# A change to a kernel

A Trainium2 kernel in Tile. Each change is traced through the code before it is run; then its result is given, and at the end why.

## The inputs

From the reference program:

~~~python
D_MODEL = 1024
BATCH = 1
SEQ = 2048
DEPTH = 1
DEC_BATCH = 8
DEC_SEQ = 1
PAST_LEN = 16384
PAGE_SIZE = 128
D_MIX = D_MODEL
D_RET = D_MIX // 2
D_LRU = D_MIX - D_RET
N_RET_HEADS = 4
RET_HEAD_DIM = D_RET // N_RET_HEADS
N_LRU_BLOCKS = 8
LRU_BLOCK = D_LRU // N_LRU_BLOCKS
CONV_LRU = 4
CONV_FFN = 3
D_FF = ((8 * D_MODEL // 3 + 127) // 128) * 128
CHUNK = 128
ROPE_BASE = 10000.0
LRU_C = 8.0
EPS = 1e-6
N_MOD = 6
D_PROJ = 4 * D_RET + 2 * D_LRU
kernel_name = "hybrid_retention_rglru_convffn_step"
_drawn_inputs = setup_inputs
def setup_inputs(seed: int = 0) -> dict:
    key = jax.random.key(seed)
    ks = jax.random.split(key, 40)
    f32 = jnp.float32
    nrm = lambda k, shape, s: jax.random.normal(k, shape, f32) * s
    L = DEPTH
    u = jax.random.uniform(ks[20], (L, D_LRU), f32, 0.9, 0.999)
    sa = u ** (1.0 / LRU_C)
    lam = jnp.log(sa) - jnp.log1p(-sa)
    return {
        "x_prompt": nrm(ks[0], (BATCH, SEQ, D_MODEL), 1.0),
        "x_sample": nrm(ks[1], (DEC_BATCH, DEC_SEQ, D_MODEL), 1.0),
        "c_prompt": nrm(ks[2], (BATCH, D_MODEL), 1.0),
        "c_sample": nrm(ks[3], (DEC_BATCH, D_MODEL), 1.0),
        "state_ret": nrm(ks[4], (L, DEC_BATCH, N_RET_HEADS, RET_HEAD_DIM, RET_HEAD_DIM), 0.5),
        "state_lru_h": nrm(ks[5], (L, DEC_BATCH, D_LRU), 0.5),
        "state_lru_conv": nrm(ks[6], (L, DEC_BATCH, CONV_LRU - 1, D_LRU), 1.0),
        "state_ffn_conv": nrm(ks[7], (L, DEC_BATCH, CONV_FFN - 1, D_FF), 1.0),
        "w_ada": nrm(ks[8], (L, D_MODEL, N_MOD * D_MODEL), 0.3 * D_MODEL ** -0.5),
        "b_ada": nrm(ks[9], (L, N_MOD * D_MODEL), 0.02),
        "g_mix": 1.0 + nrm(ks[10], (L, D_MODEL), 0.02),
        "w_in": nrm(ks[11], (L, D_MODEL, D_PROJ), D_MODEL ** -0.5),
        "conv_lru_w": nrm(ks[12], (L, CONV_LRU, D_LRU), CONV_LRU ** -0.5),
        "conv_lru_b": nrm(ks[13], (L, D_LRU), 0.02),
        "w_r": nrm(ks[14], (L, N_LRU_BLOCKS, LRU_BLOCK, LRU_BLOCK), LRU_BLOCK ** -0.5),
        "b_r": nrm(ks[15], (L, D_LRU), 0.02),
        "w_i": nrm(ks[16], (L, N_LRU_BLOCKS, LRU_BLOCK, LRU_BLOCK), LRU_BLOCK ** -0.5),
        "b_i": nrm(ks[17], (L, D_LRU), 0.02),
        "lam": lam,
        "w_out": nrm(ks[18], (L, D_MIX, D_MODEL), D_MIX ** -0.5),
        "g_ffn": 1.0 + nrm(ks[19], (L, D_MODEL), 0.02),
        "w_up_conv": nrm(ks[21], (L, D_MODEL, D_FF), D_MODEL ** -0.5),
        "w_up_gate": nrm(ks[22], (L, D_MODEL, D_FF), D_MODEL ** -0.5),
        "conv_ffn_w": nrm(ks[23], (L, CONV_FFN, D_FF), CONV_FFN ** -0.5),
        "conv_ffn_b": nrm(ks[24], (L, D_FF), 0.02),
        "w_down": nrm(ks[25], (L, D_FF, D_MODEL), D_FF ** -0.5),
        "g_final": 1.0 + nrm(ks[26], (D_MODEL,), 0.02),
    }
def setup_inputs(seed=0):
    import zlib
    import numpy as np
    out = dict(_drawn_inputs(seed))
    spreads = {}
    factors = {'b_r': 8.0, 'b_i': 7.631, 'g_ffn': 2.688, 'conv_ffn_b': 8.0, 'g_final': 2.789}
    for name, (base, spread) in spreads.items():
        noise = np.random.default_rng([zlib.crc32(name.encode()), seed]).standard_normal(out[name].shape)
        drawn = base * np.exp(spread * noise) if base else spread * noise
        out[name] = __import__('jax').numpy.asarray(drawn.astype(out[name].dtype))
    for name, factor in factors.items():
        out[name] = (out[name] * factor).astype(out[name].dtype)
    return out
~~~

## The kernel

This version passes the check below. Parts that the changes do not touch are left out, as marked.

~~~python
import math
from contextlib import ExitStack
import numpy as np
import concourse.bass as bass
import concourse.tile as tile
from concourse import mybir
from concourse._compat import with_exitstack
F32 = mybir.dt.float32
F32R = mybir.dt.float32r
BF16 = mybir.dt.bfloat16
AF = mybir.ActivationFunctionType
ALU = mybir.AluOpType
P = 128
D = 1024
KC = D // P
SEQ = 2048
NB = 8
PAST = 16384
H = 4
DFF = 2816
NFT = DFF // P
EPS = 1e-6
SCALE = P ** -0.5
LOOK, RAWS, RING = 4, 7, 8
HOW = "vmvmvmvm"
RATE = 0.25
WIDE, HASTE = 9, 200
SPLIT = (2, 5)
FIRST = 4
PM = 3
LAGB, LAG = 1, 2
GROUPS = [
# ... lines 33 to 36 left out
TMAX = max(n + s for _, n, s, _ in GROUPS)
BMAX = max(b - a for _, _, _, e in GROUPS for a, b in zip(e, e[1:]))
NCOL = SEQ + NB
LOG_G = np.log((1.0 - 2.0 ** (-5.0 - np.arange(H))).astype(np.float32)).astype(np.float64)
GAM = [float(np.exp(v)) for v in LOG_G]
PRODUCTS = {"P1": ("A11", "b11", "x", True), "P5": ("S1", "t1", "z", True), "P6": ("S2", "t2", "x", False),
            "P2": ("A12", "b21", "y", True), "P7": ("S3", "t3", "x", False), "P3": ("S4", "b22", "z", False),
            "P4": ("A22", "t4", "x", False)}
LEFT = {v[0] for v in PRODUCTS.values()}
def chunks_of(gi):
    _, n, _, edges = GROUPS[gi]
    ends = [min(e, n) for e in edges]
    return [(c, min(P, e - c)) for s, e in zip(ends, ends[1:]) for c in range(s, e, P)]
WIDTHS = sorted({w for gi in range(len(GROUPS)) for _, w in chunks_of(gi)}, reverse=True)
C_ID, C_TRI, C_MS, C_EP, C_QM, C_SP, C_KD = 0, 128, 256, 260, 264, 280, 292
NCST = C_KD + H * len(WIDTHS)
# ... lines 53 to 75 left out
def hybrid_step(ctx: ExitStack, tc: tile.TileContext, I, O):
    nc = tc.nc
    V, S, G, T = nc.vector, nc.scalar, nc.gpsimd, nc.tensor
    con = ctx.enter_context(tc.tile_pool(name="con", bufs=1))
    rp = ctx.enter_context(tc.tile_pool(name="r", bufs=3))
    wp = ctx.enter_context(tc.tile_pool(name="w", bufs=RING))
    xp = ctx.enter_context(tc.tile_pool(name="x", bufs=9))
    fp = ctx.enter_context(tc.tile_pool(name="f", bufs=12))
    tp = ctx.enter_context(tc.tile_pool(name="t", bufs=10))
    sp = ctx.enter_context(tc.tile_pool(name="s", bufs=3))
    dp = ctx.enter_context(tc.tile_pool(name="d", bufs=1, space=bass.MemoryType.DRAM))
    pm = ctx.enter_context(tc.tile_pool(name="pm", bufs=PM, space=bass.MemoryType.PSUM))
    pt = ctx.enter_context(tc.tile_pool(name="pt", bufs=8 - PM, space=bass.MemoryType.PSUM))
    def ctile(cols, name, dt=F32):
        return con.tile([P, cols], dt, tag=name, name=name)
    def ttile(name):
        return tp.tile([P, BMAX + 4], F32, tag="t", name=name)
    def psm(name):
        return pm.tile([P, 512], F32, tag="m", name=name)
    def pst(name):
        return pt.tile([P, 512], F32, tag="t", name=name)
    def slot(name, dt=F32):
        return xp.tile([P, 4, TMAX], dt, tag="x", name=name)
    def raw(name):
        return rp.tile([P, 1024], F32, tag="r", name=name)
    def rtiny(name):
        return sp.tile([P, P], F32R, tag="wide", name=name, bufs=WIDE)
    def tiny(cols, name):
        if cols == P:
            return sp.tile([P, P], F32, tag="wide", name=name, bufs=WIDE)
        return sp.tile([P, cols], F32, tag=name, name=name, bufs=1 if cols > 32 or name[:3] == "sp_" else None)
    def rows(src, pat, **kw):
        return src.rearrange(pat, **kw)
    crow = tiny(P, "c_rows")
    nc.sync.dma_start(out=crow[0:8, :], in_=rows(I["c_prompt"], "b (k c) -> (b k) c", c=P))
    nc.sync.dma_start(out=crow[8:72, :], in_=rows(I["c_sample"], "b (k c) -> (b k) c", c=P))
    cst = ctile(NCST, "cst")
    S.dma_start(out=cst, in_=I["cst"])
# ... lines 114 to 141 left out
    def load_rows_dma(i, t_, queue):
        r = 0
        for ap, n in stage[i]:
            queue.dma_start(out=t_[r:r + n, :], in_=ap)
            r += n
        return t_
    def load_rows(i, t_):
        col = sum(n for g in stage[:i] for _, n in g)
        r = sum(n for _, n in stage[i])
        q = pst("rows_ps")
        T.transpose(q[:, 0:r], t_[0:r, :], ident[0:r, 0:r])
        S.activation(out=vec[:, col:col + r], in_=q[:, 0:r], func=AF.Copy)
# ... lines 154 to 173 left out
        d_ = tiny(4, "sp_d")
        V.tensor_scalar(out=d_, in0=t_, scalar1=1.0, scalar2=None, op0=ALU.add)
        V.reciprocal(d_, d_)
        V.tensor_scalar(out=t_, in0=t_, scalar1=-1.0, scalar2=1.0, op0=ALU.mult, op1=ALU.add)
        V.tensor_tensor(out=t_, in0=t_, in1=d_, op=ALU.mult)
        for _ in range(4):
            V.tensor_tensor(out=t_, in0=t_, in1=t_, op=ALU.mult)
        V.tensor_scalar(out=d_, in0=t_, scalar1=2.0, scalar2=None, op0=ALU.add)
        V.reciprocal(d_, d_)
        V.tensor_tensor(out=t_, in0=t_, in1=d_, op=ALU.mult)
        w2_ = tiny(4, "sp_w")
        V.tensor_tensor(out=w2_, in0=t_, in1=t_, op=ALU.mult)
        V.memset(d_, 1.0 / 17.0)
        for n in (15, 13, 11, 9, 7, 5, 3, 1):
            V.tensor_tensor(out=d_, in0=d_, in1=w2_, op=ALU.mult)
            V.tensor_scalar(out=d_, in0=d_, scalar1=1.0 / n, scalar2=None, op0=ALU.add)
        V.tensor_tensor(out=d_, in0=d_, in1=t_, op=ALU.mult)
        V.tensor_scalar(out=y_, in0=lam, scalar1=-1.0, scalar2=0.0, op0=ALU.mult, op1=ALU.max)
        V.scalar_tensor_tensor(out=y_, in0=d_, scalar=2.0, in1=y_, op0=ALU.mult, op1=ALU.add)
        V.tensor_scalar(out=sp2, in0=y_, scalar1=2.0, scalar2=None, op0=ALU.mult)
    wri = ctile(8 * P, "wri")
    G.memset(wri, 0.0)
    wriv = wri.rearrange("p (g t c) -> p g t c", g=2, t=4)
    for gi, nm in enumerate(("w_r", "w_i")):
        src = I[nm][0].rearrange("(t u) d e -> u d t e", u=2)
        for u in range(2):
            nc.gpsimd.dma_start(out=wriv[64 * u:64 * u + 64, gi, :, 64 * u:64 * u + 64], in_=src[u])
    for i in range(1, len(stage)):
        if i % 2:
            two = ttile("rows")
        vrows.append(load_rows_dma(i, two[:, P * ((i - 1) % 2):P * ((i - 1) % 2) + P], nc.gpsimd))
    oc = ctile(300, "oc")
    V.memset(oc, 0.0)
    o_h = oc[:, 0:4]
    o_lc = oc[:, 4:16].rearrange("p (k t) -> p k t", t=4)
    o_hs = oc[:, 16:48].rearrange("p (b t) -> p b t", t=4)
    o_ls = oc[:, 48:80].rearrange("p (b t) -> p b t", t=4)
    o_fp = oc[:, 80:124].rearrange("p (j t) -> p j t", t=NFT)
    o_fs = oc[:, 124:300].rearrange("p (b t) -> p b t", t=NFT)
    mod = ctile(48 * 9, "mod")
    modv = mod.rearrange("p (j k b) -> p j k b", k=KC, b=9)
    units = {}
    split = {}
    once = set()
    pairs = {}
    def block():
        return wp.tile([P, 1024], F32R, tag="blk", name="wb")
    def rtile(name):
        return wp.tile([P, 512], F32, tag="raw", name=name, bufs=RAWS)
    def load_rows_of(kind, a, c):
        r_ = rtile("wr")
        nc.sync.dma_start(out=r_, in_=I[kind][0, a:a + P, c:c + 512])
        return r_
    def load_cols_of(kind, a, h):
        r_ = rtile("wr")
        nc.sync.dma_start(out=r_.rearrange("p (k c) -> p k c", c=P),
                          in_=I[kind][0, 512 * h:512 * h + 512, a:a + P].rearrange("(k p) c -> p k c", p=P))
        return r_
    def late(key):
        kind, a = key[0], key[1]
        if kind == "w_in":
            t = a // P
            return t % 4 == 3 or t >= 16 and t % 4 == 2 or t < 16 and t % 4 == 0
        return kind == "w_out" and a % 512 >= 2 * P
    def parts(key, w, src=None, lo_on=G):
        if src is None:
            nc.sync.dma_start(out=w.bitcast(F32), in_=split[key])
        else:
            S.activation(out=w[:, 0:512], in_=src, func=AF.Copy)
            lo_on.tensor_tensor(out=w[:, 512:1024], in0=src, in1=w[:, 0:512].bitcast(F32), op=ALU.subtract)
            nm = "_".join(str(v) for v in key)
            if late(key) and key not in once:
                once.add(key)
                return [w[:, 512 * i:512 * i + 512].rearrange("p (k c) -> p k c", c=P) for i in range(2)]
            split[key] = dp.tile([P, 1024], F32, tag=nm, name=nm)
            (nc.gpsimd if lo_on is G else nc.sync).dma_start(out=split[key], in_=w.bitcast(F32))
        return [w[:, 512 * i:512 * i + 512].rearrange("p (k c) -> p k c", c=P) for i in range(2)]
    def fetch(key, r_=None, lo_on=G):
        kind, a = key[0], key[1]
        if kind == "ada01":
            src = I["w_ada"][0, key[2] * P:(key[2] + 1) * P, 0:2 * D].rearrange(
                "p (j c) -> p j c", j=2)[:, :, a * 512:(a + 1) * 512]
            if isinstance(r_, tuple):
                for j in range(2):
                    nc.sync.dma_start(out=r_[j], in_=src[:, j])
            else:
                nc.sync.dma_start(out=r_.rearrange("p (j c) -> p j c", j=2), in_=src)
                r_ = (r_[:, 0:512], r_[:, 512:1024])
            units[key] = [h[:, c:c + 256] for h in r_ for c in (0, 256)]
        elif kind == "w_ada":
            r_ = [load_rows_of(kind, key[2] * P, a * D + 512 * h) for h in range(2)]
            units[key] = [r_[h][:, c:c + 256] for h in range(2) for c in (0, 256)]
        elif kind in ("w_down", "w_out"):
            units[key] = parts(key, block(), None if key in split else load_rows_of(kind, a, 512 * key[2]), lo_on)
        elif kind == "w_in":
            both = []
            for h in range(2):
                r_ = None if key + (h,) in split else load_cols_of(kind, a, h)
                both.append(parts(key + (h,), block(), r_, lo_on))
            units[key] = [(both[k // 4][0][:, k % 4, :], both[k // 4][1][:, k % 4, :]) for k in range(KC)]
        else:
            fetch_operand(key, lo_on)
    def fetch_operand(key, lo_on):
        kind, i, nm = key
        if key in split:
            units[key] = parts(key, block())
            return
        pr = pairs.setdefault((kind, i), {})
        def A(n):
            if n not in pr:
                pr[n] = load_cols_of(kind, P * (2 * i + int(n[1]) - 1), int(n[2]) - 1)
            return pr[n]
        def total(n, x, y, op):
            pr[n] = rtile("ws")
            V.tensor_tensor(out=pr[n], in0=x, in1=y, op=op)
        if nm == "S1":
            total("S1", A("A21"), A("A22"), ALU.add)
            total("S2", pr["S1"], A("A11"), ALU.subtract)
        elif nm == "S2":
            total("S4", A("A12"), pr["S2"], ALU.subtract)
        elif nm == "S3":
            total("S3", A("A11"), A("A21"), ALU.subtract)
        units[key] = parts(key, block(), A(nm) if nm[0] == "A" else pr[nm], lo_on)
        if (i == 1 or i == 2 and kind == "w_up_conv") and nm in ("A11", "A12"):
            del pr[nm]
    def mm3(out, wh, wl, xh, xl, first, last, more=False):
        T.matmul(out, wh, xh, start=first, stop=False, skip_group_check=more)
        T.matmul(out, wh, xl, start=False, stop=False, skip_group_check=more)
        T.matmul(out, wl, xh, start=False, stop=last, skip_group_check=more)
    ada_ps = {}
    def ada_mm(j, k):
        if k == 0:
            ada_ps[j] = pst("ada")
        ada_acc(ada_ps[j], units.pop(("w_ada", j, k)), k)
        if k == KC - 1:
            ada_finish([(j, 0)], ada_ps[j])
    def ada_first(u, k):
        if k == 0:
            ada_ps[u] = pst("ada")
        ada_acc(ada_ps[u], units.pop(("ada01", u, k)), k)
        if k == KC - 1:
            ada_finish([(0, 4 * u), (1, 4 * u)], ada_ps[u])
    def ada_acc(ps, quarters, k):
        for i, w in enumerate(quarters):
            T.matmul(ps[32 * i:32 * i + 32, 0:256], cT[:, 32 * k:32 * k + 32], w,
                     start=(k == 0), stop=(k == KC - 1))
    def ada_finish(parts, ps):
        sb = rp.tile([P, 256], F32, tag="junk", name="ada_sb", bufs=1)
# ... lines 322 to 325 left out
        qv = q[:, 0:256].rearrange("p (h i b) -> p i h b", h=2, i=4)
        ni = 4 // len(parts)
        for n, (j, k0) in enumerate(parts):
            nk = 2 * ni
# ... lines 330 to 338 left out
    def advance(lst):
        while lst:
            try:
                next(lst[0])
                return True
            except StopIteration:
                lst.pop(0)
        return False
    def urgent(gen, offset=HASTE):
        while True:
            with tc.high_priority(offset=offset):
                try:
                    next(gen)
                except StopIteration:
                    return
            yield
    def drain(*lists):
        for lst in lists:
            while advance(lst):
                pass
    Sret = [None] * H
    fs = ctile(64, "fs")
    fsv = fs.rearrange("p (k b) -> p k b", b=NB)
    def fsplit(src, n, name, home=None):
        if home is not None:
            hi, lo = home
        else:
            hi = fp.tile([P, BMAX], F32R, tag="f", name=name + "h")
            lo = fp.tile([P, BMAX], F32R, tag="f", name=name + "l")
        S.activation(out=hi[:, 0:n], in_=src, func=AF.Copy)
        G.tensor_tensor(out=lo[:, 0:n], in0=src, in1=hi[:, 0:n].bitcast(F32), op=ALU.subtract)
        return hi[:, 0:n], lo[:, 0:n]
    def onorm(o, w, on, eps):
        st6 = tiny(6, "bst")
        V.bn_stats(st6[0:w, :], o)
        mv = tiny(2, "bmv")
        V.bn_aggr(mv[0:w, :], st6[0:w, :])
        rs = tiny(2, "brs")
        G.tensor_scalar(out=rs[0:w, 0:1], in0=mv[0:w, 1:2], scalar1=1.0, scalar2=eps,
                        op0=ALU.mult, op1=ALU.add)
        G.tensor_tensor(out=rs[0:w, 1:2], in0=rs[0:w, 0:1], in1=mhalf[0:w, 0:1], op=ALU.pow)
        V.tensor_scalar(out=on, in0=o, scalar1=mv[0:w, 0:1], scalar2=rs[0:w, 1:2],
                        op0=ALU.subtract, op1=ALU.mult)
    class Group:
        def __init__(g, gi):
            g.gi = gi
            g.tok0, g.ntok, g.ns, edges = GROUPS[gi]
            g.TC = g.ntok + g.ns
            g.blocks = list(zip(edges, edges[1:]))
            g.chunks = chunks_of(gi)
            g.pieces = [(c, min(P, g.TC - c)) for c in range(0, g.TC, P)]
            g.heads, g.mixt, g.r1, g.lru = {}, {}, {}, {}
            g.xt, g.rope, g.mix, g.flast = {}, None, None, None
            g.started, g.sq, g.cv, g.fft, g.up, g.past = set(), {}, {}, {}, {}, {}
            g.last = gi == len(GROUPS) - 1
        def npr(g, b):
            return min(b[1], g.ntok) - b[0]
        def xk(g, k):
            return g.x[k // 4][:, k % 4, :]
        def rows(g, c0, w, xp_, xs_):
            n = min(w, g.ntok - c0)
            out = [(0, n, xp_[0, g.tok0 + c0:g.tok0 + c0 + n, :])]
            return out + ([(n, w - n, xs_[:, 0, :])] if n < w else [])
        def xload_dma(g, i):
            c0, w = g.pieces[i]
            xt = raw("xt")
            for r, n, src in g.rows(c0, w, I["x_prompt"], I["x_sample"]):
                nc.sync.dma_start(out=xt[r:r + n, :], in_=src)
            return xt
        def xload(g):
            g.x = [slot("x") for _ in range(2)]
            for i, (c0, w) in enumerate(g.pieces):
                xt = g.xt.pop(i) if i in g.xt else g.xload_dma(i)
                if i not in g.r1:
                    g.xstat(i, w, xt)
# ... lines 414 to 424 left out
        def xstats(g):
            for i, (_, w) in enumerate(g.pieces):
                g.xstat(i, w, g.xload_dma(i))
                yield
        def xstat(g, i, w, xt):
            ss = tiny(4, "ss")
            for u in range(2):
                junk = rp.tile([P, 512], BF16, tag="junk", name="junk", bufs=1)
                S.activation(out=junk[0:w, :], in_=xt[0:w, u * 512:(u + 1) * 512], func=AF.Square,
                             accum_out=ss[0:w, u:u + 1])
            V.tensor_tensor(out=ss[0:w, 2:3], in0=ss[0:w, 0:1], in1=ss[0:w, 1:2], op=ALU.add)
            V.tensor_scalar(out=ss[0:w, 3:4], in0=ss[0:w, 2:3], scalar1=1.0 / D, scalar2=EPS,
                            op0=ALU.mult, op1=ALU.add)
            r_ = sp.tile([P, 1], F32, tag="r1", name="r1", bufs=8)
            G.tensor_tensor(out=r_[0:w, :], in0=ss[0:w, 3:4], in1=mhalf[0:w, 0:1], op=ALU.pow)
            g.r1[i] = r_
        def rope_load(g, b):
            if g.rope is None:
                g.rope = slot("rope")[:, 0:2, :]
            nc.sync.dma_start(out=g.rope[:, :, b[0]:b[1]],
                              in_=I["rope"][:, :, g.tok0 + b[0]:g.tok0 + b[1]].rearrange("a p t -> p a t"))
        def hstart(g):
            g.halloc()
            g.rope_load((0, g.TC))
            yield
        def halloc(g):
            g.hh, g.hl = [[slot(n, F32R) for _ in range(2)] for n in ("hh", "hl")]
        def norm1(g, b, how):
            bc = pst("bc") if g.gi else psm("bc")
            for i, (c0, w) in enumerate(g.pieces):
                a0, a1 = max(c0, b[0]), min(c0 + w, b[1])
                if a0 < a1:
                    dg = tiny(P, "dg")
                    V.tensor_scalar(out=dg[0:w, 0:a1 - a0], in0=ident[0:w, a0 - c0:a1 - c0],
                                    scalar1=g.r1[i][0:w, 0:1], scalar2=None, op0=ALU.mult)
                    T.matmul(bc[:, a0 - b[0]:a1 - b[0]], ones[0:w, :], dg[0:w, 0:a1 - a0],
                             start=True, stop=True)
            yield
            yield from g.hnorm(b, bc, 1, 0, how)
# ... lines 464 to 493 left out
        def proj(g, unit, b):
            n = b[1] - b[0]
            q = psm("proj")
            for k in range(KC):
                mm3(q[:, 0:n], *unit[k], g.hh[k // 4][:, k % 4, b[0]:b[1]], g.hl[k // 4][:, k % 4, b[0]:b[1]],
                    k == 0, k == KC - 1)
            return q[:, 0:n]
        def head_item(g, p, j, b):
            n = b[1] - b[0]
            q = g.proj(units["w_in", 512 * j + P * p], b)
            if j == 0 and b == g.blocks[0]:
                drain(soon)
                g.heads[p] = slot("head")
            dst = g.heads[p][:, j, b[0]:b[1]]
            if j < 2:
                tb = ttile("rotb")
                co, si = g.rope[:, 0, b[0]:b[1]], g.rope[:, 1, b[0]:b[1]]
                V.tensor_tensor(out=dst, in0=q, in1=co, op=ALU.mult)
                V.tensor_tensor(out=tb[0:64, 0:n], in0=q[64:128], in1=si[64:128], op=ALU.mult)
                V.tensor_tensor(out=tb[64:128, 0:n], in0=q[0:64], in1=si[0:64], op=ALU.mult)
                G.tensor_tensor(out=dst, in0=dst, in1=tb[:, 0:n], op=ALU.add)
            elif j == 2:
                S.activation(out=dst, in_=q, func=AF.Copy)
            else:
                S.activation(out=dst, in_=q, func=AF.Tanh, scale=0.5)
                V.scalar_tensor_tensor(out=dst, in0=dst, scalar=1.0, in1=q, op0=ALU.add, op1=ALU.mult)
        def ret(g, p):
            hd = g.heads[p]
            Q, K_, V_, SG = (hd[:, j, :] for j in range(4))
# ... lines 523 to 537 left out
            def part_b(c0, w, o):
                s = slice(c0, c0 + w)
                kt, vt, sT = last[c0]
                first = Sret[p] is None
                T.matmul(o[0:w, 0:P], sT[0:w, 0:w], vt[0:w], start=True, stop=first)
                if not first:
                    T.matmul(o[0:w, 0:P], Q[:, s], Sret[p], start=False, stop=True)
                T.matmul(o[:, P:2 * P], kt[0:w], vt[0:w], start=True, stop=True)
                sn = con.tile([P, P], F32, tag="S", name="S", bufs=H + 1)
# ... lines 547 to 555 left out
            def part_c(c0, w, q):
                s = slice(c0, c0 + w)
                T.transpose(q[:, 0:w], last.pop(c0)[0:w, :], ident[0:w, 0:w])
                V.scalar_tensor_tensor(out=SG[:, s], in0=q[:, 0:w], scalar=0.5, in1=SG[:, s],
                                       op0=ALU.mult, op1=ALU.mult)
            nch = len(g.chunks)
            at = 0 if p < H - 1 else nch - 1
            for i in range(nch + LAG):
                if i == at and g.ns:
                    yield from g.ret_samples(p, last)
                q = o = None
# ... lines 567 to 569 left out
                if 0 <= i - LAGB < nch:
                    o = pst("o")
                    part_b(*g.chunks[i - LAGB], o)
                if i == at + LAG and g.ns:
                    q_ = pst("oT")
                    T.transpose(q_[:, 0:P], last.pop(g.ntok), ident)
                    sv = SG[:, g.ntok:g.TC].rearrange("p (h c) -> p c h", h=2)
                    V.scalar_tensor_tensor(
                        out=sv, in0=q_[:, 0:P].rearrange("p (c x) -> p c x", x=32)[:, :, 0:2],
                        scalar=0.5, in1=sv, op0=ALU.mult, op1=ALU.mult)
                if 0 <= i - LAG:
                    part_c(*g.chunks[i - LAG], pst("oT") if q is None else q[:, 384:512])
                    for b in g.blocks:
                        if sum(g.chunks[i - LAG]) == b[0] + g.npr(b):
# ... lines 584 to 586 left out
            if g.last:
                nc.sync.dma_start(out=O["ret_p"][0, 0, p], in_=Sret[p])
        def ret_samples(g, p, last):
            hd = g.heads[p]
            s = slice(g.ntok, g.TC)
            Q, K_, V_ = (hd[:, j, s] for j in range(3))
            sr = raw("sret")
            srv = sr.rearrange("p (b v) -> p b v", v=P)
            nc.sync.dma_start(out=srv, in_=I["state_ret"][0, :, p].rearrange("b k v -> k b v"))
            n3 = 3 * NB
            kv = tiny(2 * n3, "kv3")
            for i, src in enumerate((K_, V_)):
                V.tensor_copy(kv[:, i * n3:(i + 1) * n3].rearrange("p (t b) -> p t b", b=NB),
                              src.unsqueeze(1).to_broadcast([P, 3, NB]))
            q = pst("kvTs")
            T.transpose(q[0:n3, 0:P], kv[:, 0:n3], ident)
# ... lines 603 to 607 left out
            parts = []
            for i, src in enumerate((kt, vt)):
                hi, mix = rtiny("khi")[0:n3], rtiny("kmix")[0:n3]
                m1, m2 = (cst[0:n3, C_SP + 2 * i + c:C_SP + 2 * i + c + 1] for c in range(2))
                S.activation(out=hi, in_=src, func=AF.Copy)
                V.tensor_scalar(out=hi, in0=hi.bitcast(F32), scalar1=m2, scalar2=None, op0=ALU.mult)
                V.scalar_tensor_tensor(out=mix, in0=src, scalar=m1, in1=hi.bitcast(F32),
                                       op0=ALU.mult, op1=ALU.add)
                parts.append(mix)
            vm = rp.tile([P, 1024], F32R, tag="r", name="vm")
            V.tensor_tensor(out=vm[0:n3].rearrange("p (b v) -> p b v", v=P),
# ... lines 619 to 643 left out
            for u in range(2):
                z = pst("outer")
                T.matmul(z, parts[0], vm[0:n3, u * 512:(u + 1) * 512], start=True, stop=True)
                V.scalar_tensor_tensor(out=sr[:, u * 512:(u + 1) * 512], in0=sr[:, u * 512:(u + 1) * 512],
                                       scalar=GAM[p], in1=z, op0=ALU.mult, op1=ALU.add)
            nc.sync.dma_start(out=O["ret_s"][0, :, p].rearrange("b k v -> k b v"), in_=srv)
        def home(g, p, j, b):
            if p < H - 1:
                return None
            if g.mix is None:
                g.mix = slot("mix", F32R)
            return [g.mix[:, j + i, b[0]:b[1]] for i in range(2)]
        def lru_x(g, t, b):
# ... lines 657 to 666 left out
            g.lru[t, b] = None
            soon.append(g.lru_chain(t, b, xl, xc))
        def lru_g(g, t, b):
            n = b[1] - b[0]
            q = g.proj(units["w_in", 2560 + P * t], b)
            while g.lru[t, b] is None:
                advance(soon)
            hs, xc = g.lru.pop((t, b))
            S.activation(out=xc, in_=q, func=AF.Gelu_apprx_tanh)
            V.tensor_tensor(out=xc, in0=xc, in1=hs, op=ALU.mult)
            g.mixt.setdefault(4 + t, {})[b] = fsplit(xc, n, "ml")
        def lru_chain(g, t, b, xl, xc):
# ... lines 679 to 700 left out
            G.tensor_tensor(out=s_, in0=s_, in1=rec, op=ALU.mult)
            if g.gi == 0 and b[0] == 0:
                V.memset(s_[:, 0:1], 0.5)
            G.tensor_tensor(out=ti, in0=ti, in1=s_, op=ALU.mult)
# ... lines 705 to 713 left out
        def down_item(g, keys, parts, jg, b, m):
            np_, n = g.npr(b), b[1] - b[0]
            q = psm("down")
            for i, key in enumerate(keys):
                wh, wl = (v[:, m % 4, :] for v in units[key])
                xh, xl = parts[i][b]
                mm3(q[:, 0:n], wh, wl, xh, xl, i == 0, i == len(keys) - 1)
            xs = g.xk(m)[:, b[0]:b[0] + np_]
            V.scalar_tensor_tensor(out=xs, in0=q[:, 0:np_], scalar=modv[:, jg, m, 0:1], in1=xs,
# ... lines 723 to 729 left out
        def gate_samples(g, jg, u, n):
            t0 = tiny(8 * n, "gs").rearrange("p (k b) -> p k b", b=NB)
            ks = slice(n * u, n * u + n)
            k0 = n * u % 4
            xs = g.x[n * u // 4][:, k0:k0 + n, g.ntok:g.TC]
            V.tensor_tensor(out=t0, in0=fsv[:, ks, :], in1=modv[:, jg, ks, 1:9], op=ALU.mult)
            V.tensor_tensor(out=xs, in0=xs, in1=t0, op=ALU.add)
        def square(g, b, k, last):
            n = b[1] - b[0]
            t0 = ttile("sq")[:, 0:n]
            S.activation(out=t0, in_=g.xk(k)[:, b[0]:b[1]], func=AF.Square)
            sq = g.sq.setdefault(b, [])
            sq.append(t0)
            if 1 < len(sq) and not last:
                V.tensor_tensor(out=sq[0], in0=sq[0], in1=sq.pop(), op=ALU.add)
        def norm2(g, b):
            n = b[1] - b[0]
            acc, sq = g.sq.pop(b)
            bc = pst("bc2")
            z = bc[:, 512 - 16:512]
            pcs = [(i, min(i, n - P), min(P, n - i)) for i in range(0, n, P)]
            for i, (_, r0, _) in enumerate(pcs):
                for a in (acc, sq):
                    T.matmul(z[:, 2 * i:2 * i + 2], a[:, r0:r0 + P], ones[:, 0:2],
                             start=(a is acc), stop=(a is sq))
            ss = tiny(8, "ss2")
            k = len(pcs)
            V.tensor_scalar(out=ss[:, 0:k], in0=z[:, 0:2 * k].rearrange("p (i t) -> p i t", t=2)[:, :, 0],
                            scalar1=1.0 / D, scalar2=EPS, op0=ALU.mult, op1=ALU.add)
# ... lines 759 to 766 left out
        def hi(g, nm, k):
            return g.op[nm][:, k, 0:g.n]
        def lo(g, nm, k):
            return g.op[nm][:, k, BMAX:BMAX + g.n]
        def scaled(g, k, c, n, bc, out):
            V.scalar_tensor_tensor(out=out[:, 0:n], in0=g.xk(k)[:, c:c + n], scalar=modv[:, 4, k, 0:1],
                                   in1=bc[:, 0:n], op0=ALU.mult, op1=ALU.mult)
        def hilo(g, nm, k, src, B=None):
            hi, lo = g.hi(nm, k), g.lo(nm, k)
            if B is None:
                S.activation(out=hi, in_=src, func=AF.Copy)
                V.tensor_tensor(out=lo, in0=src, in1=hi.bitcast(F32), op=ALU.subtract)
            else:
                S.activation(out=hi, in_=src, func=AF.Identity, bias=B)
                V.scalar_tensor_tensor(out=lo, in0=src, scalar=B, in1=hi.bitcast(F32),
                                       op0=ALU.add, op1=ALU.subtract)
        def operands1(g, b, bc):
            g.n = n = b[1] - b[0]
            g.op = {v: slot("op", F32R) for v in ("b11", "b21")}
            g.keep32 = slot("keep")
            for k in range(KC):
                g.scaled(k, b[0], n, bc, g.raw32(k))
                g.hilo("b11" if k < 4 else "b21", k % 4, g.raw32(k), modv[:, 3, k, 0:1])
                yield
        def raw32(g, k):
            return g.keep32[:, k % 4, BMAX * (k // 4):BMAX * (k // 4) + g.n]
        def operands2(g, b, bc):
            n, np_ = g.n, g.npr(b)
            B = [modv[:, 3, k, 0:1] for k in range(KC)]
            tails = []
            if np_ < n:
                rb = bc[:, np_:n].unsqueeze(1).to_broadcast([P, 4, NB])
                for u in range(2):
# ... lines 800 to 805 left out
                    V.tensor_tensor(out=tv, in0=tv, in1=modv[:, 3, ks, 0:1].to_broadcast([P, 4, NB]),
                                    op=ALU.subtract)
                    tails.append(tv)
            def second(k):
                r_ = ttile("h32")[:, 0:n]
                g.scaled(k, b[0], np_, bc, r_)
                if tails:
                    V.tensor_copy(r_[:, np_:n], tails[k // 4][:, k % 4, :])
                return r_
            g.op["t1"] = slot("op", F32R)
            c12 = []
            for k in range(4):
                c12.append(second(k))
                t1 = ttile("t1")[:, 0:n]
                V.tensor_tensor(out=t1, in0=c12[k], in1=g.raw32(k), op=ALU.subtract)
# ... lines 821 to 839 left out
            for k in range(4):
                t4 = ttile("t4")[:, 0:n]
                V.scalar_tensor_tensor(out=t4, in0=g.raw32(4 + k), scalar=B[4 + k], in1=g.raw32(k),
                                       op0=ALU.add, op1=ALU.subtract)
                t4s.append(t4)
            yield
            g.op["t4"] = slot("op", F32R)
# ... lines 847 to 849 left out
        def product(g, st, key, nm, bank, start, tile):
            wh, wl = units.pop(key)
            if start:
                st[bank] = tile("q" + bank)
            q = st[bank][:, 0:g.n]
            for k in range(4):
                mm3(q, wh[:, k, :], wl[:, k, :], g.hi(nm, k), g.lo(nm, k), start and k == 0, k == 3, not start)
            return q
        def keep(g, q, name, more=None, pool=None):
            t = ttile(name) if pool is None else pool.tile([P, BMAX], F32, tag="f", name=name)
            with tc.high_priority(offset=2 * HASTE):
                if more is None:
                    S.activation(out=t[:, 0:g.n], in_=q, func=AF.Copy)
                else:
                    V.tensor_tensor(out=t[:, 0:g.n], in0=q, in1=more[:, 0:g.n], op=ALU.add)
            return t
        def quad_item(g, st, kind, i, what, out, apart):
# ... lines 867 to 870 left out
            q = g.product(st, (kind, i, left), right, bank, start,
                          psm if bank == "y" and i < 3 else pst)
            p1 = st.get("p1")
            if what == "P1":
# ... lines 875 to 879 left out
            elif what == "P2":
                out(2 * i, 0, q, None if apart else st.pop("p1"))
            elif what == "P7":
                out(2 * i + 1, 1, q, st.pop("p5"))
            elif what == "P3":
                out(2 * i, 1, q, st.pop("u2"))
            else:
                out(2 * i + 1, 0, q, st.pop("p1") if apart else None)
        def up_out(g, ft, l, q, more):
            n = g.n
            st = g.up.setdefault(ft, {})
            u, cv = ttile("u"), ttile("cv")
            st[l] = u
            with tc.high_priority(offset=2 * HASTE):
                if more is None:
                    S.activation(out=u[:, 2:2 + n], in_=q, func=AF.Copy)
                else:
# ... lines 897 to 900 left out
            if l == 0:
                S.activation(out=u[:, 0:2], in_=o_fp[:, :, ft], func=AF.Copy)
                st["c"] = sp.tile([P, 2], F32, tag="uc", name="uc", bufs=8)
                S.activation(out=st["c"], in_=u[:, n:n + 2], func=AF.Copy)
                g.conv(ft, 0)
            if len(st) == 3:
                np_ = g.npr(g.blocks[1])
                S.activation(out=st[1][:, 0:2], in_=st["c"], func=AF.Copy)
# ... lines 909 to 926 left out
        def fhome(g, ft, b):
            if ft < NFT - 2:
                return None
            if g.flast is None:
                g.flast = slot("flast", F32R)
            return [g.flast[:, 2 * (ft % 2) + i, b[0]:b[1]] for i in range(2)]
        def gate_out(g, ft, l, q, more):
            n = g.n
            cv = g.cv.pop((ft, l))[:, 0:n]
            if more is not None:
                t = more[:, 0:n]
                with tc.high_priority(offset=2 * HASTE):
                    V.tensor_tensor(out=t, in0=q, in1=more[:, 0:n], op=ALU.add)
                q = t
            V.tensor_tensor(out=cv, in0=cv, in1=q, op=ALU.mult)
            g.fft.setdefault(ft, {})[g.blocks[l]] = fsplit(cv, n, "ff", g.fhome(ft, g.blocks[l]))
        def final(g, b):
            if b[1] == g.TC and g.ns:
                for u in range(2):
                    g.gate_samples(5, u, 4)
            for c0 in range(b[0], b[1], P):
# ... lines 948 to 950 left out
                for u in range(2):
# ... lines 952 to 954 left out
                    junk = rp.tile([P, 512], BF16, tag="junk", name="junk", bufs=1)
                    S.activation(out=junk[0:w, :], in_=q[0:w, :], func=AF.Square,
                                 accum_out=ss[0:w, u:u + 1])
                    qs.append(q)
                V.tensor_tensor(out=ss[0:w, 2:3], in0=ss[0:w, 0:1], in1=ss[0:w, 1:2], op=ALU.add)
                V.tensor_scalar(out=ss[0:w, 3:4], in0=ss[0:w, 2:3], scalar1=1.0 / D, scalar2=EPS,
# ... lines 961 to 963 left out
                for u in range(2):
                    yu, gu = y[0:w, u * 512:(u + 1) * 512], g.gfin[0:w, u * 512:(u + 1) * 512]
                    V.scalar_tensor_tensor(out=yu, in0=qs[u][0:w, :], scalar=ss[0:w, 4:5], in1=gu,
                                           op0=ALU.mult, op1=ALU.mult)
                for r, n, dst in g.rows(c0, w, O["y_prompt"], O["y_sample"]):
                    nc.sync.dma_start(out=dst, in_=y[r:r + n, :])
                yield
        def final_end(g, b):
# ... lines 972 to 974 left out
            for u in (1, 0):
                for i, (_, r0, _) in enumerate(pcs):
                    q = (psm if u == 0 and i else pst)("yT")
                    for k in range(4):
                        T.transpose(q[:, k * P:(k + 1) * P], g.x[u][:, k, b[0] + r0:b[0] + r0 + P], ident)
                    qs[i, u] = q
            acc, sq = g.sq.pop(b)
            z = pst("fz")
            for i, (_, r0, _) in enumerate(pcs):
                for a in (acc, sq):
                    T.matmul(z[:, 2 * i:2 * i + 2], a[:, r0:r0 + P], ones[:, 0:2], start=(a is acc), stop=(a is sq))
            ss, k = tiny(8, "ss2"), len(pcs)
            V.tensor_scalar(out=ss[:, 0:k], in0=z[:, 0:2 * k].rearrange("p (i t) -> p i t", t=2)[:, :, 0],
                            scalar1=1.0 / D, scalar2=EPS, op0=ALU.mult, op1=ALU.add)
            G.tensor_tensor(out=ss[:, 4:4 + k], in0=ss[:, 0:k], in1=mhalf[:, 0:k], op=ALU.pow)
            for i, (c, r0, w) in enumerate(pcs):
                y = slot("y").rearrange("p a t -> p (a t)")
                for u in (1, 0):
                    yu, gu, r_ = y[:, u * 512:(u + 1) * 512], g.gfin[:, u * 512:(u + 1) * 512], ss[:, 4 + i:5 + i]
                    if i == 1:
                        S.activation(out=yu, in_=qs[i, u], func=AF.Identity, scale=r_)
                        G.tensor_tensor(out=yu, in0=yu, in1=gu, op=ALU.mult)
                    else:
                        V.scalar_tensor_tensor(out=yu, in0=qs[i, u], scalar=r_, in1=gu, op0=ALU.mult, op1=ALU.mult)
                    for r, m, dst in g.rows(b[0] + c, w, O["y_prompt"], O["y_sample"]):
                        (nc.sync if u else S).dma_start(out=dst[:, u * 512:(u + 1) * 512],
                                                        in_=yu[c - r0 + r:c - r0 + r + m, :])
            yield
    def put(c0, n, dsts):
        q = pst("oT")
        T.transpose(q[0:n, 0:P], oc[:, c0:c0 + n], ident)
        sb = tiny(P, "osb")
        S.activation(out=sb[0:n, :], in_=q[0:n, 0:P], func=AF.Copy)
        r = 0
        for ap, m in dsts:
            nc.sync.dma_start(out=ap, in_=sb[r:r + m, :])
            r += m
    def small_outputs():
        put(0, 80, [(rows(O["lru_h_p"], "o b (t c) -> (o b t) c", c=P), 4),
                    (rows(O["lru_conv_p"], "o b k (t c) -> (o b k t) c", c=P), 12),
                    (rows(O["lru_h_s"], "o b (t c) -> (o b t) c", c=P), 32),
                    (O["lru_conv_s"][0, :, 2, :].rearrange("b (t c) -> b t c", c=P), 32)])
        put(80, 44, [(rows(O["ffn_conv_p"], "o b j (t c) -> (o b j t) c", c=P), 44)])
        put(124, 88, [(O["ffn_conv_s"][0, 0:4, 1, :].rearrange("b (t c) -> b t c", c=P), 88)])
        put(212, 88, [(O["ffn_conv_s"][0, 4:8, 1, :].rearrange("b (t c) -> b t c", c=P), 88)])
        nc.sync.dma_start(out=O["lru_conv_s"][0, :, 0:2, :], in_=I["state_lru_conv"][0, :, 1:3, :])
        nc.sync.dma_start(out=O["ffn_conv_s"][0, :, 0, :], in_=I["state_ffn_conv"][0, :, 1, :])
    gs = [Group(i) for i in range(len(GROUPS))]
    def group_items(g, nxt):
        out = []
        def add(keys, rate, fn, *a):
            out.append((keys, rate, fn, a))
        def head(p, by_block=False):
            jb = [(j, b) for j in range(4) for b in g.blocks]
            if by_block:
                jb.sort(key=lambda v: v[1])
            early = p == H - 1
            for n, (j, b) in enumerate(jb):
                if n == 4 and early:
                    add([], 0, lambda: (drain(bg), bg.append(g.ret(p))))
                add([("w_in", 512 * j + P * p)] if b == g.blocks[0] else [], 1,
                    g.head_item, p, j, b)
            if not early:
                add([], 0, lambda: bg.append(g.ret(p)))
        def lru(t):
            for c, fn in ((2048, g.lru_x), (2560, g.lru_g)):
                for b in g.blocks:
                    add([("w_in", c + P * t)] if b == g.blocks[0] else [], 1, fn, t, b)
        def out_(ps, order, rate):
            rows_, its, had = [512 * i + P * p for p in ps for i in range(2)], [], None
            def item(b, m, ks, norm):
                while any(b not in g.mixt.get(q, {}) for p in ps for q in (p, 4 + p)):
                    advance(bg)
                g.down_item(ks, [g.mixt[q] for p in ps for q in (p, 4 + p)], 2, b, m)
# ... lines 1049 to 1052 left out
                past = g.past.setdefault(b, [])
                past.append(m)
                if len(past) > 1:
                    g.square(b, past[-2], False)
                if len(past) == KC:
                    g.square(b, m, True)
                    soon.append(urgent(g.norm2(b)))
            for b, m in order:
                ks = [("w_out", a, m // 4) for a in rows_]
                its.append(([] if had == m // 4 else ks, rate, item, (b, m, ks, H - 1 in ps)))
                had = m // 4
            return its
        quads = {}
        def quad(kind, i, what, rate=1):
            st = quads.setdefault((kind, i), {})
            out_fn = g.up_out if kind == "w_up_conv" else g.gate_out
            add([(kind, i, PRODUCTS[what][0])], rate, g.quad_item, st, kind, i, what, out_fn, (kind, i) in early)
        def dn(ii, order, rate=1):
            fts, its, had = [2 * i + j for i in ii for j in range(2)], [], None
            def item(ks, b, m):
                g.down_item(ks, [g.fft[ft] for ft in fts], 5, b, m)
                if g.last and NFT - 1 in fts and b == g.blocks[-1]:
                    g.gate_samples(5, m, 1)
                    g.square(b, m, (b, m) == order[-1])
            for b, m in order:
                ks = [("w_down", P * ft, m // 4) for ft in fts]
                its.append(([] if had == m // 4 else ks, rate, item, (ks, b, m)))
                had = m // 4
            return its
        both = [(b, m) for h in range(2) for b in g.blocks for m in range(4 * h, 4 * h + 4)]
        apart = ([(g.blocks[0], m) for m in range(KC)] + [(g.blocks[1], m) for m in (4, 5, 6, 7, 0, 1, 2, 3)])
        UP, GATE = "w_up_conv", "w_up_gate"
# ... lines 1085 to 1089 left out
        out.extend(out_((0,), both, 0.25))
        n = len(out)
        lru(1)
        head(2)
# ... lines 1094 to 1103 left out
        for it in its:
            out.append(it)
            due += 0.45 * min(it[1], 1)
            if ahead and due >= 1:
                due -= 1
                key = ahead.pop(0)
                add([key], 0, units.pop, key)
        for kind in (UP, GATE):
            for what in ("P1", "P2"):
# ... lines 1113 to 1122 left out
        for i in range(1, np_):
            if nxt is not None and i == 4:
                add([], 0, lambda: bg.append(nxt.xstats()))
            d = dn((i - 1,), both) if i < np_ - 1 else []
            some = [(kind, what) for kind in (UP, GATE) for what in seq
                    if (kind, i) not in early or what not in ("P1", "P2")]
            for n, (kind, what) in enumerate(some):
                quad(kind, i, what)
                take = 0 if n < 1 else 1 if n < 2 and i > 1 else 2
                out.extend(d[:take])
                d = d[take:]
            out.extend(d)
        if nxt is not None:
            def start():
                drain(bg)
                soon.append(nxt.xload())
                soon.append(nxt.hstart())
                soon.extend(nxt.norm1(b, HOW) for b in nxt.blocks)
            add([], 0, start)
        def gain():
            g.gfin = raw("gfin")
            nc.sync.dma_start(out=g.gfin, in_=I["g_final"][None, :].to_broadcast([P, D]))
        add([], 0, gain)
        if g.last:
            add([], 0, small_outputs)
        last = dn((np_ - 2, np_ - 1), apart, 2)
        for n, b in enumerate(g.blocks):
            out.extend(last[KC * n:KC * n + KC])
            add([], 0, lambda b=b: soon.append((g.final_end if g.last and b == g.blocks[-1] else g.final)(b)))
        return out
    items = []
    for gi, g in enumerate(gs):
        its = group_items(g, gs[gi + 1] if gi + 1 < len(gs) else None)
        if gi == 0:
            todo = [(j, k) for j in (2, 4, 3, 5) for k in range(KC)]
            mixed, c = [], 0.0
            for n, it in enumerate(its):
                mixed.append(it)
                if n >= 8 and todo:
                    c += 0.75 * min(it[1], 1)
                    if c >= 1:
                        c -= 1
                        j, k = todo.pop(0)
                        mixed.append(([("w_ada", j, k)], 0, ada_mm, (j, k)))
            its = mixed
        items += its
# ... lines 1169 to 1176 left out
    def weight(key):
        return 2 if key[0] in ("w_in", "w_ada") else 1
    got, credit, seen = 0, 0.0, 0
    for n, (u, k) in enumerate((u, k) for u in range(2) for k in range(KC)):
        if n % 3 == 0 and n < 9:
            next(xl)
            next(xl)
        if n == 2:
            fetch(order[0], lo_on=V)
        fetch(("ada01", u, k), more[n])
        if n == 3:
# ... lines 1188 to 1191 left out
    for _ in range(KC + 1):
        advance(soon)
    fetch(order[1], lo_on=V)
    g.rope_load(g.blocks[0])
    for i in (3, 4, 5):
        g.xt[i] = g.xload_dma(i)
        if i < 5:
            fetch(order[i - 1], lo_on=V)
    soon.insert(0, xl)
    while soon[0] is xl:
        advance(soon)
    g.rope_load(g.blocks[1])
    got = FIRST
    for n, (keys, rate, fn, a) in enumerate(items):
        if n == 6:
            for i in range(1, len(stage)):
                load_rows(i, vrows[i])
            lru_constants()
        seen += len(keys)
        while got < len(order) and sum(weight(k) for k in order[seen:got]) < LOOK:
            k = order[got]
            near = k[0] == "w_out" and k[1] % 512 >= 2 * P or k[0] in ("w_up_conv", "w_up_gate") and k[1] < 3
            fetch(k, lo_on=V if near else G)
            got += 1
        fn(*a)
# ... lines 1217 to 1219 left out
        credit += rate if rate < 2 else 1
        while credit >= 1:
            credit -= 1
            advance(bg)
    drain(soon, bg)
_INS = ["x_prompt", "x_sample", "c_prompt", "c_sample", "state_ret", "state_lru_h", "state_lru_conv",
# ... lines 1226 to 1228 left out
_OUTS = [("y_prompt", (1, SEQ, D)), ("y_sample", (NB, 1, D)), ("ret_p", (1, 1, H, P, P)),
# ... lines 1230 to 1232 left out
_TC = {"schedule_with_timeline_sim": True}
def kernel(**inputs):
    import concourse.bacc as bacc
    from concourse.bass_utils import run_bass_kernel_spmd
    nc = bacc.Bacc("TRN2", target_bir_lowering=False, num_devices=1)
    arrays, ins, outs = {}, {}, {}
    cst, rope = _constants()
    for name, a in [(n, inputs[n]) for n in _INS] + [("cst", cst), ("rope", rope)]:
        a = np.ascontiguousarray(a)
        arrays["in_" + name] = a
        ins[name] = nc.dram_tensor("in_" + name, a.shape, mybir.dt.from_np(a.dtype), kind="ExternalInput").ap()
    for name, shape in _OUTS:
        outs[name] = nc.dram_tensor("out_" + name, shape, F32, kind="ExternalOutput").ap()
    with tile.TileContext(nc, **_TC) as tc:
        hybrid_step(tc, ins, outs)
    r = run_bass_kernel_spmd(nc, [arrays], core_ids=[0])
    return tuple(r.results[0]["out_" + name] for name, _ in _OUTS)
~~~

## The check

Each version is built for the chip and then run in the instruction-level simulator with its race detector on. The run must end, and the outputs must be finite and agree with the reference within bounds. A version can fail by a data race, a semaphore race, a deadlock, NaN or inf, wrong values, a read of memory that it has not written, or a refusal by the build. The simulator fills memory that was never written with NaN and refuses most reads of bytes that still belong to an earlier tile. Tile gives a tile its slot at its first write; tiles of one tag take their slots in the order in which the code first writes them, while other ready work may be reordered; a deadlock over slots is found when the kernel is built.

## Change 1, to the kernel above

~~~diff
--- before.py
+++ after.py
@@ -216,18 +216,24 @@
     split = {}
     once = set()
     pairs = {}
+    writes, last_load = [], [None]
+    def write_out(n):
+        while len(writes) > n:
+            dst, src = writes.pop(0)
+            with tc.issue_after(last_load[0].ins):
+                nc.sync.dma_start(out=dst, in_=src)
     def block():
         return wp.tile([P, 1024], F32R, tag="blk", name="wb")
     def rtile(name):
         return wp.tile([P, 512], F32, tag="raw", name=name, bufs=RAWS)
     def load_rows_of(kind, a, c):
         r_ = rtile("wr")
-        nc.sync.dma_start(out=r_, in_=I[kind][0, a:a + P, c:c + 512])
+        last_load[0] = nc.sync.dma_start(out=r_, in_=I[kind][0, a:a + P, c:c + 512])
         return r_
     def load_cols_of(kind, a, h):
         r_ = rtile("wr")
-        nc.sync.dma_start(out=r_.rearrange("p (k c) -> p k c", c=P),
-                          in_=I[kind][0, 512 * h:512 * h + 512, a:a + P].rearrange("(k p) c -> p k c", p=P))
+        last_load[0] = nc.sync.dma_start(
+            out=r_.rearrange("p (k c) -> p k c", c=P), in_=I[kind][0, 512 * h:512 * h + 512, a:a + P].rearrange("(k p) c -> p k c", p=P))
         return r_
     def late(key):
         kind, a = key[0], key[1]
@@ -237,7 +243,7 @@
         return kind == "w_out" and a % 512 >= 2 * P
     def parts(key, w, src=None, lo_on=G):
         if src is None:
-            nc.sync.dma_start(out=w.bitcast(F32), in_=split[key])
+            last_load[0] = nc.sync.dma_start(out=w.bitcast(F32), in_=split[key])
         else:
             S.activation(out=w[:, 0:512], in_=src, func=AF.Copy)
             lo_on.tensor_tensor(out=w[:, 512:1024], in0=src, in1=w[:, 0:512].bitcast(F32), op=ALU.subtract)
@@ -246,7 +252,7 @@
                 once.add(key)
                 return [w[:, 512 * i:512 * i + 512].rearrange("p (k c) -> p k c", c=P) for i in range(2)]
             split[key] = dp.tile([P, 1024], F32, tag=nm, name=nm)
-            (nc.gpsimd if lo_on is G else nc.sync).dma_start(out=split[key], in_=w.bitcast(F32))
+            writes.append((split[key], w.bitcast(F32)))
         return [w[:, 512 * i:512 * i + 512].rearrange("p (k c) -> p k c", c=P) for i in range(2)]
     def fetch(key, r_=None, lo_on=G):
         kind, a = key[0], key[1]
@@ -273,6 +279,7 @@
             units[key] = [(both[k // 4][0][:, k % 4, :], both[k // 4][1][:, k % 4, :]) for k in range(KC)]
         else:
             fetch_operand(key, lo_on)
+        write_out(2)
     def fetch_operand(key, lo_on):
         kind, i, nm = key
         if key in split:
~~~

### Trace

1. The diff in order.
 - Hunk 1 adds the list `writes`, the cell `last_load`, and `write_out(n)`, which pops the oldest pair and issues a sync DMA under `tc.issue_after` while more than `n` pairs wait. `load_rows_of` and `load_cols_of` (tag `raw`) record their DMA in `last_load`.
 - Hunk 2: the reload in `parts` from `split[key]` into a `blk` block also records its DMA.
 - Hunk 3: the store of the block `w` to the DRAM tile `split[key]` is no longer issued on the spot; the pair goes into `writes`.
 - Hunk 4: `fetch` ends with `write_out(2)`.

2. Operands and queue. The old store went on gpsimd or sync; the new one always goes on sync. Source `w.bitcast(F32)` and destination are both [128, 1024] F32, so there is no cast, and the Trainium skill's page on DMA ties only cast and accumulate to GpSimd. Legal, and closed.

3. Is `last_load[0]` ever None when `write_out` pops? A pair is appended only in the branch of `parts` with `src` given. Such a `src` is an `rtile` filled by `load_rows_of` or `load_cols_of`, or a sum of such tiles, so a load was recorded earlier. The `ada01` fetches record nothing, but they append nothing either. Closed by the order of the calls.

4. Can the deferral hold a `blk` slot until a cycle forms? `RING` is 8. After each fetch at most two pairs remain; inside a `w_in` fetch two more are appended, so four can wait. A steady stream of writing fetches puts block N's store after about block N+2, or N+4 for a `w_in` pair. Block N+8 needs a freed `blk` slot, block N's or another's, and it is first written after that store is in program order. The added edge points from the store to an earlier-traced load on the same engine, and that load fills a `raw` tile or a block traced before the store. No backward edge is seen in the steady stream.

5. Does a reload find its DRAM bytes written? `split[key] = dp.tile(...)` makes `key in split` true at once, while the store may be traced later. Any fetch of that key before its pair is popped traces a read of a tile with no writer. The question is which pairs are popped late or never.

6. Middle of group 0. Keys that are not late append a pair on first fetch; every further pair pushes out an older one. With three pairs k0, k1, k2, the fetch of k2 pops k0. Each store follows within two further pairs. In the `apart` order of the last `dn`, the half m//4 = 0 of four `ft` keys is fetched, then half 1, then half 0 again on the second block. The four half-1 pairs have pushed out all four half-0 pairs by then, so the reload has a writer. Closed.

7. End of group 0. The last two pairs, from `w_down`, stay in `writes`. Group 1 begins with `w_in` keys; t = a // 128 gives late for t % 4 == 0 and 3 below 16. These were put in `once` on their first fetch and append pairs on their second, two per key. So the leftovers are pushed out early in group 1, long before `w_down` is reloaded. Closed for this boundary.

8. End of the late keys in group 1. After group 0, non-late keys are in `split` and only reload. The only remaining writers are late keys whose second fetch is still to come: `w_in` of some tiles and some of `w_out` with `a % 512 >= 256`. Each appends once, because `split[key]` is then set. When the last of them is fetched, `write_out(2)` leaves exactly two pairs. The call is `len(writes) > 2`; with length 2 it pops nothing.

9. Is there a later append or another flush? In groups after 1 every key takes the `src is None` path, which appends nothing. The only call of `write_out` in the new code is the one at the end of `fetch`, with 2; the program ends with `drain(soon, bg)` and no `write_out(0)`. The left-out lines are unchanged and cannot name the new function. So two pairs stay in the list to the end, and two DRAM tiles have no store at all.

10. Is there a third group to reload them? The `GROUPS` lines are left out. The printed code bounds it: `norm2` places `z` in columns 496 to 511 of the same bank as the broadcast, and `up_out`/`gate_out` use two blocks per group, each at most one 512-column bank. Space also decides: two groups covering 2056 columns need TMAX of at least 1028, so the nine `x` slots take 9 × 4 × 1028 × 4 = 148,032 bytes per partition. Adding `blk` 8 × 4096 = 32,768, `raw` 7 × 2048 = 14,336, and `r` 3 × 4096 = 12,288 gives 207,424 bytes. The `f` and `t` tiles for BMAX near 514 add 12 × 2056 + 10 × 2072 = 45,392 bytes, about 252,800 in all, above the roughly 208 KiB (212,992) usable per the Trainium skill's SBUF page. The original builds, so there are at least three groups. The `once` scheme, which stores on the second fetch, fits that.

11. The failing trip. In group 2 the fetch of the last late key, a `w_out` or late `w_in` half, finds `key in split` and traces `dma_start(out=w..., in_=split[key])`. The DRAM tile was never written by any instruction. The exact key depends on `group_items` lines left out, but some two such keys exist and are fetched again in group 2. The reload would then read a DRAM tile that holds only NaN fill.

12. Weighing. The missing store is certain on every schedule, since it is a matter of tracing order and not of timing. Steps 2 to 4 give no other fault. The first symptom is the read of a DRAM tile with no writer, whether the builder or the simulator reports it; NaN in the outputs would be the second form. The forecast is a failure by a read of memory never written.

Verdict before the run: it reads memory that it has not written, or goes out of bounds (chance of passing: 5 in 100).

### Result

The version produced NaN or inf.

~~~text
NonfiniteError: w_out_384_1_12812 has 131072 nan elements, 100%
~~~

## Trying a fix

Steps 8, 9 and 11 found it: `w_out_384_1_12812` is the DRAM tile of key `("w_out", 384, 1)`, late because 384 % 512 >= 256. Its 131072 NaN elements are all 128 × 1024, as `write_out(2)` strands its pair. Every reload must first flush `writes`; one placed in `parts` covers all kinds.

~~~diff
--- before.py
+++ after.py
@@ -244,4 +244,5 @@
     def parts(key, w, src=None, lo_on=G):
         if src is None:
+            write_out(0)
             last_load[0] = nc.sync.dma_start(out=w.bitcast(F32), in_=split[key])
         else:
~~~

Every read of `split[key]` now follows, in program order, the store of each waiting pair, so no reload can meet an unwritten tile. Writing streams keep their delay of two pairs. A flushed store is tied to a load traced before it, and blocks are held for less time than before, which argues against a deadlock. The remaining risk is a new order of stores and loads on the sync queue, or a second fault behind the NaN; neither is seen. Chance of passing: 88 in 100.

The patched version passed the check.

The run confirms that flushing before each reload removes the NaN; the patched version was not run on a chip. It cures the fault and keeps the deferral in runs of writing fetches. It gives up the delay for every pair still waiting at a reload. "Every reload must first flush `writes`" is too strong: only the reloaded key's store has to come first. No other printed place needs mending.

## Why change 1 failed

The rule comes from the code: an entry in a list is not a store. A list drained by length keeps its newest entries until something else is appended, while `key in split` is true from the moment the DRAM tile is created.

Before the change, the branch that set `split[key]` also issued the store at once, so every later reload had a writer. A chip would be harmed, because the store is absent from the program and the reload brings arbitrary DRAM bytes into the weights.

The trace in hindsight. Steps 8 and 9 decided it, and the run of the patched version bears them out.

Step 4 is false in "or N+4 for a `w_in` pair": a `w_in` fetch leaves its own two pairs, and the next writing `w_in` fetch, blocks N+2 and N+3, pops both, so in that stream block N's store follows block N+3 at the latest. Step 6's "within two further pairs" is false for such a block too: when another writing `w_in` fetch comes next, the first block of a `w_in` pair waits for three further pairs. Step 4 also treated only a steady stream of writing fetches; reloads and first late fetches take `blk` slots without popping. The result settles that doubt: the program was built and ran.

Step 10's sums recount correctly; its group count was inferred because `GROUPS` is left out. Step 11 left the key open because of `group_items`. Step 12's first symptom is what happened: the simulator reported the read of the unwritten DRAM tile as NaN on that tile, not as NaN in the outputs, so the result is classed as NaN.

To carry over. When a change defers stores into a list drained by length, find the last append and count what stays behind. Then check, at every reload before and after that append, whether it treats an entry still in the list as already written.
